# A change to a kernel

A Trainium2 kernel in raw Bass. Each change is traced through the code before it is run; then its result is given, and at the end why.

## The inputs

From the reference program:

~~~python
D_MODEL = 1024
BATCH = 1
SEQ = 256
DEPTH = 2
HEAD_DIM = 64
NA_HEADS = 8
DIFF_HEADS = 4
GQA_Q_HEADS = 8
GQA_KV_HEADS = 2
BRANCH_WIDTH = 512
N_BRANCHES = 3
D_FF = 2816
GRID_W = 64
NA_WIN_ROWS = 8
NA_WIN_COLS = 16
WINDOW = 128
BLOCK = 128
T5_BUCKETS = 32
T5_MAX_DIST = 128
T5_HEADS = DIFF_HEADS + GQA_Q_HEADS
NEG_INF = -1e30
EPS = 1e-6
PROJ_SPLITS = (
    NA_HEADS * HEAD_DIM, NA_HEADS * HEAD_DIM, NA_HEADS * HEAD_DIM,
    DIFF_HEADS * 2 * HEAD_DIM, DIFF_HEADS * 2 * HEAD_DIM, DIFF_HEADS * 2 * HEAD_DIM,
    GQA_Q_HEADS * HEAD_DIM, GQA_KV_HEADS * HEAD_DIM, GQA_KV_HEADS * HEAD_DIM,
)
W_IN_COLS = sum(PROJ_SPLITS)
PROJ_OFFSETS = tuple(sum(PROJ_SPLITS[:i + 1]) for i in range(len(PROJ_SPLITS) - 1))
DEPTH_2 = 1
CTX_LEN = 256
ATTN_HEADS = 8
ATTN_KV_HEADS = 2
GQA_GROUP = ATTN_HEADS // ATTN_KV_HEADS
RET_HEADS = 4
RET_QK_DIM = 64
RET_V_DIM = 128
ATTN_WIDTH = ATTN_HEADS * HEAD_DIM
RET_WIDTH = RET_HEADS * RET_V_DIM
PROJ_DIM = sum(PROJ_SIZES)
def setup_inputs(seed=0):
    out = dict(first_inputs(seed))
    for name, value in second_inputs(seed + 1).items():
        if name != "x":
            out[name + "_2"] = value
    return out
def setup_inputs(seed=0):
    import zlib
    import numpy as np
    out = dict(_drawn_inputs(seed))
    spreads = {}
    factors = {'b_gate': 8.0,
     'na_rpb': 3.671,
     'diff_subln_g': 3.543,
     'gqa_sink': 8.0,
     'b_ada_2': 5.007,
     'norm1_g_2': 3.627,
     'attn_q_norm_2': 8.0,
     'attn_k_norm_2': 8.0,
     'ret_gn_g_2': 5.542,
     'ret_gn_b_2': 8.0,
     'norm2_g_2': 3.077,
     'moe_b_grp_2': 8.0,
     'moe_b_exp_2': 7.673}
    for name, (base, spread) in spreads.items():
        noise = np.random.default_rng([zlib.crc32(name.encode()), seed]).standard_normal(out[name].shape)
        drawn = base * np.exp(spread * noise) if base else spread * noise
        out[name] = jnp.asarray(drawn.astype(out[name].dtype))
    for name, factor in factors.items():
        out[name] = (out[name] * factor).astype(out[name].dtype)
    return out
~~~

## The kernel

This version passes the check below. Parts that the changes do not touch are left out, as marked.

~~~python
import math
from contextlib import ExitStack
import numpy as np
import concourse.bass as bass
from concourse import mybir
ALU = mybir.AluOpType
ACT = mybir.ActivationFunctionType
F32 = mybir.dt.float32
FR = mybir.dt.float32r
U32 = mybir.dt.uint32
I32 = mybir.dt.int32
AX = mybir.AxisListType
P = 128
T = 256
TT = T // P
D = 1024
KD = D // P
# ... lines 18 to 20 left out
HD = 64
# ... lines 22 to 61 left out
        at, n = CONST[name]
# ... lines 63 to 71 left out
    row, col = (t // 64).astype(np.float32), (t % 64).astype(np.float32)
# ... lines 73 to 116 left out
    same = [a for a in range(u) if ada_buffer(a) == ada_buffer(u)]
    return same[-1] if same else None
LATE_BLOCK, LATE_TURNS = 1, 2
STORE_AT, T5_AT, NA_AT = 20, 23, (28, 33)
def bias_tables(l, i, b):
    if i or not 3 <= b < FF_BLOCKS:
        return []
# ... lines 124 to 129 stand in the diff
        plan.extend([(kind, key, c, 0), (kind, key, c, 1)])
    def ffn(key):
        for b in range(FF_BLOCKS + 1):
            if b < FF_BLOCKS:
                add("ffn_gate", key, b)
                add("ffn_up", key, b)
            if b:
                add("ffn_down", key, b - 1)
    for l in range(DEPTH):
# ... lines 139 to 149 stand in the diff
        ffn((l, 1))
    for c in range(9):
        add("w_in2", 0, c)
    plan.extend(("w_out2", 0, c, half) for half in range(2) for c in range(4))
    for pair in range(BLOCKS // 2):
# ... lines 155 to 169 left out
    def step(self, k=1):
        self.n += k
        return self.n - 1
def build(nc, I, out):
    ctx = ExitStack()
    with ctx:
        def sb(name, shape, dt=F32):
            return ctx.enter_context(nc.sbuf_tensor(name, shape, dt))
        def ev(name):
            return ctx.enter_context(nc.semaphore(name))
        ps = ctx.enter_context(nc.psum_tensor("ps", [P, 8, 512], F32))
# ... lines 181 to 186 left out
        mT = sb("mT", [P, KD, T])
        rs = sb("rs", [P, T])
# ... lines 189 to 191 left out
        ones = sb("ones", [P, P])
        vec = sb("vec", [P, 256])
        eps = sb("eps", [P, 1])
# ... lines 195 to 202 left out
        subg = sb("subg", [P, 2])
# ... lines 204 to 235 left out
        V, QK, yT, gT, Z, T5, S, PT, hh = zone(
# ... lines 237 to 256 left out
        flat = lambda a: a.rearrange("p a b -> p (a b)")
# ... lines 258 to 260 left out
        ctok = flat(yT[:, 0:8, :]).rearrange("p (a n) -> p a n", a=TT)
        otok = flat(mT[:, :, :]).rearrange("p (a n) -> p a n", a=TT)
        vrow = PT[:, 0, 0:256].rearrange("p (a n) -> p a n", a=2)
        padt = PT[:, 0, 256:384]
        lamrow = flat(T5[:, :, :])[:, 512:1024]
        lamprod = flat(T5[:, :, :])[:, 1024:1280]
        t5row = flat(T5[:, :, :])[0:12, 0:512]
        bucket = flat(T5[:, :, :])[0:32, 1280:1792]
        ada_row = PT[:, 1, :].rearrange("p (a n) -> p a n", a=2)
        cT, hcT = gT[:, 0:8, :], gT[:, 8:16, :]
        Dm = gT[:, :, :].rearrange("p (h k) t -> p h k t", h=4)
        VR = flat(T5[:, :, :])[:, 0:2048].rearrange("p (a n) -> p a n", a=4)
        VA = flat(V[:, :, :])[:, 0:512].rearrange("p (a n) -> p a n", a=4)
        raw = flat(Z[:, :, :]).rearrange("p (a n) -> p a n", a=6)
        WG = PT[:, 0, :].rearrange("p (k n) -> p k n", k=KD)
        tmpD = flat(mT[:, :, :])[:, 0:512]
        earlier, slot_no = moe_const[:, 0:P], moe_const[:, P:3 * P]
# ... lines 278 to 288 left out
        ident, anti = const("ident"), const("anti")
# ... lines 290 to 300 left out
        pair_used = ev("pair_used")
# ... lines 302 to 304 left out
        gate_scaled = ev("gate_scaled")
# ... lines 306 to 309 left out
        work_ready = ev("work_ready")
        work_free = ev("work_free")
# ... lines 312 to 314 left out
        rms = ev("rms_ready")
        h_ready = ev("normed_ready")
        sg_ready = ev("silu_ready")
        smax = ev("row_max_ready")
        qk_ready = ev("scores_ready")
# ... lines 320 to 325 stand in the diff
        n_ready = ev("head_norm_ready")
        hid_ready = ev("hidden_ready")
        order = ev("dve_order")
        setup = ev("setup_ready")
# ... lines 330 to 406 left out
        def _(sp):
# ... lines 408 to 414 left out
            def later_loads():
                sp.dma_start(C[:, P:CONST_KEPT], I["consts"][:, P:CONST_KEPT]).then_inc(loads, 16)
                sp.dma_start(PT[0:12, 1, :], I["consts"][0:12, CONST_KEPT + 512:CONST_N]).then_inc(loads, 16)
# ... lines 418 to 522 left out
        def _(pe):
# ... lines 524 to 526 left out
            def mm(o, lhsT, rhs, start, stop, then=None, **kw):
                ins = nc.tensor.matmul(o, lhsT, rhs, start=start, stop=stop, skip_group_check=True, **kw)
                if then is not None:
                    ins.then_inc(then, 1)
                elif st["pairs"]:
                    ins.then_inc(pair_used, st["pairs"])
                    st["pairs"] = 0
                elif st["ada"]:
                    ins.then_inc(ada_used, st["ada"])
                    st["ada"] = 0
                elif st["plain"]:
                    ins.then_inc(plain_used, st["plain"])
                    st["plain"] = 0
                return ins
# ... lines 541 to 544 left out
            def begin():
                if turns.n >= WORK:
                    pe.wait_ge(work_free, turns.n - WORK + 1)
                return ps[:, turns.bank(), :]
            def dve_did(n):
                pe.wait_ge(work_free, n + 1)
            def take(kind):
                i = st["taken"]
                assert plan[i][0] == kind, (plan[i], kind)
                st["taken"] += 1
                if i in split_no:
                    n = split_no[i]
                    pe.wait_ge(low_ready, n + 1)
                    return split_place(n)[0:2]
                tile, loaded, count = piece_place(i)
                pe.wait_ge(loaded, count)
                return tile
# ... lines 562 to 602 left out
            def bias(l, i, b):
# ... lines 604 to 635 left out
            def late_vectors():
# ... lines 637 to 639 left out
                nc.tensor.transpose(bank[:, 128:128 + VEC_B], vrow[0:VEC_B, 1, :],
                                    ident[0:VEC_B, 0:VEC_B]).then_inc(work_ready, 1)
# ... lines 642 to 645 left out
            def ffn(l, i):
                for b in range(FF_BLOCKS + 1):
                    if b < FF_BLOCKS:
                        two_tiles("ffn_gate", begin(), h_wait=b == 0, then=work_ready)
# ... lines 650 to 658 left out
                    if ada_unit(l, i, b) is not None:
# ... lines 660 to 662 left out
                    if ada_unit(l, i, b - 1) is not None:
                        ada_columns(ada_unit(l, i, b - 1))
                    bias(l, i, b)
# ... lines 666 to 678 left out
            bank = begin()
            nc.tensor.transpose(bank[:, 0:48], vrow[0:48, 0, :], ident[0:48, 0:48]).then_inc(work_ready, 1)
            turns.step()
            pe.wait_ge(xload, due(xload, 16))
            for b in range(4):
                bank = begin()
                for f in range(2):
                    for tt in range(TT):
                        k = 2 * b + f
                        ins = nc.tensor.transpose(bank[:, f * T + tt * P:f * T + (tt + 1) * P],
                                                  xtok[:, tt, k * P:(k + 1) * P], ident)
# ... lines 690 to 692 left out
            for l in range(DEPTH):
                ffn(l, 0)
                proj = {}
                for c in range(15):
                    bank = begin()
# ... lines 698 to 713 left out
                    proj[c] = turns.step()
                    if c == 0:
                        squares_by_strip()
                    if c == 1:
# ... lines 718 to 742 stand in the diff
                        w = take("w_gate")
                        for f in range(2):
                            for j in range(4):
                                last = i % 2 == 1 and j == 3
                                mm3(ps[:, m % 2, f * T:(f + 1) * T], at(w, j * 256 + f * P),
# ... lines 748 to 804 stand in the diff
                        for f in range(2):
                            for j in range(4):
                                k = 4 * half + j
                                if c == 0 and f == 0:
                                    pe.wait_ge(m_ready, due(m_ready))
                                mm(ps[:, c, f * T:(f + 1) * T], w[:, j * 256 + f * P:j * 256 + (f + 1) * P],
                                   mT[:, k, :], half + f + j == 0, k == KD - 1,
# ... lines 812 to 816 left out
            for b in range(4):
                bank = begin()
                for f in range(2):
                    for tt in range(TT):
                        k = 2 * b + f
                        ins = nc.tensor.transpose(bank[:, f * T + tt * P:f * T + (tt + 1) * P],
                                                  ctok[:, tt, k * P:(k + 1) * P], ident)
                ins.then_inc(work_ready, 1)
                turns.step()
            bank = begin()
# ... lines 827 to 852 left out
            def side(kind, piece):
                n = 512 if piece in (0, 1, 4, 5) else 256
                if kind == "ss":
                    pe.wait_ge(sq_ready, due(sq_ready))
                    bank = begin()
                    mm(bank[:, 0:n], const("head_ones"), S[:, piece % 2, 0:n], True, True, then=work_ready)
                else:
                    if piece <= 3:
                        pe.wait_ge(n_ready, due(n_ready))
                    else:
                        dve_did(idx[piece])
# ... lines 864 to 882 left out
            t_idx, pv_idx = {}, {}
            dve_did(turns.n - 1)
            for s in range(19):
                if s < 16:
                    h, q = s // 2, s % 2
                    base = (h % 2) * 64
                    kt_ = 4 if h % 2 == h // 4 else 6
# ... lines 890 to 894 left out
                    base = (r % 2) * 64
# ... lines 896 to 915 left out
                if 0 <= u < 16:
                    h, q = u // 2, u % 2
                    ob = (h % 2) * 64
# ... lines 919 to 935 left out
            def logits_and_squares(b):
                if b == 0:
                    pe.wait_ge(wg_ready, 1)
                    pe.wait_ge(work_free, turns.n)
# ... lines 940 to 1053 left out
            def experts(first, last):
                x_idx = gather(first // QUAD)
                y_idx = None
                for pair in range(first // 2, last // 2):
# ... lines 1058 to 1064 left out
                    t_idx = turn_hidden()
# ... lines 1066 to 1107 left out
        def _(act):
# ... lines 1109 to 1111 left out
            def look():
                act.wait_ge(work_ready, turns.n + 1)
                return ps[:, turns.bank(), :]
            def halves(free=0):
                while may_split(st["split"], st["used"], free):
# ... lines 1117 to 1122 left out
                    nc.scalar.activation(high, W[:, i % RAW, :], ACT.Copy).then_inc(high_ready, 1)
# ... lines 1124 to 1127 left out
            def round_and_square(gain, early=False, ahead=False):
                for b in range(4):
                    act.wait_ge(x_tiles, due(x_tiles))
                    for k in (2 * b, 2 * b + 1):
                        nc.scalar.activation(hh[:, k, :], xT[:, k, :], ACT.Copy, scale=gain(k)).then_inc(norm_h, 1)
# ... lines 1133 to 1139 left out
            def strips_out():
                act.wait_ge(sum_ready, due(sum_ready))
                nc.scalar.activation(rs[:, :], ps[:, 0, 0:T], ACT.Copy).then_inc(part_ready, 1)
            def root():
                act.wait_ge(sum_ready, due(sum_ready))
                nc.scalar.activation(rs[:, :], ps[:, 1, 0:T], ACT.Sqrt, bias=eps[:, :], scale=1.0 / (32 * D))\
                    .then_inc(rms, 1)
            def norm(src, last=False, rs_free=0):
                for b in range(4):
                    act.wait_ge(x_tiles, due(x_tiles))
                    nc.scalar.activation(mT[:, 2 * b:2 * b + 2, :], src[:, 2 * b:2 * b + 2, :], ACT.Square).then_inc(sq_ready, 1)
# ... lines 1151 to 1155 left out
                if rs_free:
                    act.wait_ge(work_free, rs_free)
                nc.scalar.activation(rs[:, :], bank[:, 0:T], ACT.Sqrt, bias=eps[:, :], scale=1.0 / D).then_inc(rms, 1)
                turns.step()
            def set_up():
# ... lines 1161 to 1164 left out
                nc.scalar.activation(lf[:, :], dect[:, :], ACT.Ln, bias=1.0).then_inc(act_setup, 1)
                nc.scalar.activation(sc_[:, :, 0], cols("c"), ACT.Silu)
                nc.scalar.activation(sc_[:, :, 1], cols("c_ctx"), ACT.Silu).then_inc(act_setup, 1)
            def ffn(l, i):
                for b in range(FF_BLOCKS):
# ... lines 1170 to 1176 left out
                    act.wait_ge(work_free, turns.n + 1)
# ... lines 1178 to 1184 left out
                    turns.step((ada_unit(l, i, b) is not None) + (ada_unit(l, i, b - 1) is not None))
# ... lines 1186 to 1188 left out
                turns.step(ada_unit(l, i, FF_BLOCKS - 1) is not None)
# ... lines 1190 to 1212 left out
            for l in range(DEPTH):
# ... lines 1214 to 1216 left out
                for c in range(15):
                    used(2)
                    act.wait_ge(work_ready, turns.n + 1)
                    turns.step()
                    if c == 0:
# ... lines 1222 to 1230 stand in the diff
                        if s >= 16:
                            h = s - 16
                            for q in range(TT):
                                nc.scalar.activation(es[:, b, q:q + 1], sink[:, l * 8 + h:l * 8 + h + 1], ACT.Exp,
                                                     bias=nm[:, b, q:q + 1])
                        for q in range(TT):
                            ins = nc.scalar.activation(S[:, b, q * T:(q + 1) * T], S[:, b, q * T:(q + 1) * T], ACT.Exp,
                                                       bias=nm[:, b, q:q + 1], accum_out=sm[:, b, q:q + 1])
                        ins.then_inc(exps, 1)
                        if s % 2 == 1:
                            act.wait_ge(gate_scaled, due(gate_scaled))
                            for f in range(2):
                                t = s - 1 + f
                                g = gT[:, (t // 8 % 2) * 8 + t % 8, :]
# ... lines 1245 to 1266 stand in the diff
                ffn(l, 1)
            norm(xT)
            turns.step(4)
            turns.step()
            norm(xT)
            norm(cT, rs_free=turns.n)
            def evac_wait(n):
                act.wait_ge(work_free, n + 1)
            idx = {}
            def square(piece):
                n = 512 if piece in (0, 1) else 256
                evac_wait(idx[piece])
                nc.scalar.activation(S[:, piece % 2, 0:n], raw[:, piece, 0:n], ACT.Square).then_inc(sq_ready, 1)
            def side(kind, piece):
                if kind == "ss":
                    n = 512 if piece in (0, 1) else 256
                    bank = look()
                    nc.scalar.activation(PT[:, piece % 2, 0:n], bank[:, 0:n], ACT.Sqrt, bias=eps[:, :],
                                                 scale=1.0 / HD).then_inc(rms, 1)
# ... lines 1286 to 1288 left out
            for g in range(13):
                if g >= 11:
                    bank = look()
                    nc.scalar.activation(S[:, 2 + g % 2, :], bank[:, 0:512], ACT.Tanh, scale=0.5)\
# ... lines 1293 to 1299 left out
            def decay(h):
# ... lines 1301 to 1303 left out
                nc.scalar.activation(ctxd, dist, ACT.Exp, bias=lf256[:, h:h + 1], scale=lf[:, h:h + 1])
                nc.scalar.activation(tmpD.rearrange("p (a t) -> p a t", a=2), dist, ACT.Exp,
                                     bias=lf256[:, 4 + h:5 + h], scale=dect[:, 4 + h:5 + h])
                nc.scalar.activation(own, own, ACT.Exp).then_inc(dexp, 1)
            decay(0)
            for s in range(19):
                if s % 4 == 1 and s // 4 + 1 < 4:
                    decay(s // 4 + 1)
                if s < 16:
                    b = s % 4
                    act.wait_ge(smax, due(smax))
                    nc.scalar.activation(S[:, b, :], ps[:, 2 + s % 2, :], ACT.Exp, bias=nm[:, b, 0:1],
                                         accum_out=sm[:, b, 0:1]).then_inc(exps, 1)
                    turns.step()
                if 0 <= s - 1 < 16:
                    b = (s - 1) % 4
                    act.wait_ge(rc_ready, due(rc_ready))
                    nc.scalar.activation(S[:, b, :], S[:, b, :], ACT.Copy, scale=rc[:, b, 0:1]).then_inc(p_ready, 1)
# ... lines 1322 to 1326 left out
            for j in range(2):
                act.wait_ge(work_free, turns.n - 1 + j)
                nc.scalar.activation(mT[:, 4 + 2 * j:6 + 2 * j, :], mT[:, 2 * j:2 * j + 2, :], ACT.Square).then_inc(sq_ready, 1)
            for j in range(2):
                bank = look()
                nc.scalar.activation(S[:, j, :], bank[:, 0:512], ACT.Sqrt, bias=eps[:, :], scale=1.0 / P).then_inc(rms, 1)
                turns.step()
            def scaled_x(k):
                nc.scalar.activation(hT[:, k, :], xT[:, k, :], ACT.Copy, scale=G1[:, 2, k:k + 1]).then_inc(h_ready, 1)
# ... lines 1336 to 1343 left out
            nc.scalar.activation(rs[:, :], ps[:, WORK + (turns.n + 3) % WORK, 0:T], ACT.Copy).then_inc(part_ready, 1)
# ... lines 1345 to 1347 left out
            nc.scalar.activation(rstd_of[:, :], ps[:, 1, 0:TT], ACT.Sqrt, bias=eps[:, :],
                                 scale=1.0 / (32 * D)).then_inc(rms, 1)
            act.wait_ge(rtok_ready, 1)
            for j in range(4):
                bank = look()
                nc.scalar.activation(by_part(h2h, j), bank.rearrange("p (m k) -> p k m", k=KD), ACT.Copy,
                                     scale=rtok[:, j // 2:j // 2 + 1]).then_inc(norm_h, 1)
# ... lines 1355 to 1381 left out
            nc.scalar.activation(rs[:, :], ps[:, 0, 0:T], ACT.Copy).then_inc(part_ready, 1)
# ... lines 1383 to 1387 left out
            for q in range(2):
                nc.scalar.activation(otok[:, 1, q * 512:(q + 1) * 512], ps[:, WORK + 2 + q, :], ACT.Copy,
                                     scale=lamt[:, 1:2]).then_inc(otile_act, 1)
        @block.vector
        def _(dve):
# ... lines 1393 to 1396 left out
            def take():
                dve.wait_ge(work_ready, turns.n + 1)
                return ps[:, turns.bank(), :]
            def give(ins):
                ins.then_inc(work_free, 1)
                return turns.step()
            def given():
                dve.wait_ge(work_free, turns.n)
# ... lines 1405 to 1442 left out
            def norm_factor():
                dve.wait_ge(rms, due(rms))
                v.reciprocal(rstd[:, :], rs[:, :]).then_inc(rstd_ready, 1)
# ... lines 1446 to 1450 left out
            def norm(src, dst, gain, shift=None, pairs=False, last=False):
                if last:
                    dve.wait_ge(rms, due(rms))
                    v.reciprocal(rstd[:, :], rs[:, :]).then_inc(last_norm, 1)
                    dve.wait_ge(last_norm, 1)
                else:
                    take()
                    dve.wait_ge(rms, due(rms))
# ... lines 1459 to 1472 left out
            def residual(scale, waited=False):
# ... lines 1474 to 1490 left out
            def ada_columns(u):
                bank = take()
                bias = cols("b_ada")[:, 2 * u:2 * u + 2].rearrange("p (a n) -> p a n", n=1).to_broadcast([P, 2, 2])
                give(v.tensor_tensor(MOD[:, 2 * u:2 * u + 2, :], bank[:, 0:4].rearrange("p (a n) -> p a n", n=2),
                                     bias, ALU.add))
            def late_vectors():
# ... lines 1497 to 1500 left out
                for l in range(DEPTH):
                    scale = 1.0 - (0.8 - 0.6 * math.exp(-0.3 * l))
# ... lines 1503 to 1508 left out
                v.tensor_copy(rt[:, 1, 0:1], eps[:, :]).then_inc(t5r, 1)
# ... lines 1510 to 1529 left out
            def bias(l, i, b):
# ... lines 1531 to 1538 left out
            def ffn(l, i):
                for b in range(FF_BLOCKS):
# ... lines 1541 to 1560 left out
                    if ada_unit(l, i, b) is not None:
                        ada_rows(ada_unit(l, i, b))
                    if ada_unit(l, i, b - 1) is not None:
                        ada_columns(ada_unit(l, i, b - 1))
                    bias(l, i, b)
                    if b:
                        used(2)
                if ada_unit(l, i, FF_BLOCKS - 1) is not None:
                    ada_columns(ada_unit(l, i, FF_BLOCKS - 1))
                used(2)
            v.memset(ones[:, :], 1.0).then_inc(setup, 1)
            link(v.memset(padt, 0.0))
            v.memset(eps[:, :], EPS).then_inc(pad_ready, 1)
# ... lines 1574 to 1578 left out
            given()
            for b in range(4):
                bank = take()
                give(v.tensor_copy(flat(xT[:, 2 * b:2 * b + 2, :]), bank))
                given()
                v.tensor_copy(rt[:, 0, b:b + 1], eps[:, :]).then_inc(x_tiles, 1)
# ... lines 1585 to 1587 left out
            for l in range(DEPTH):
                ffn(l, 0)
                update_and_split(0.5, lambda k: col("norm_g", l * 24 + 8 + k))
                for c in range(15):
# ... lines 1592 to 1600 left out
                    if c in (4, 5, 10, 11):
                        at = (c - 4) * 256 if c < 6 else 512 + (c - 10) * 256
                        for tt in range(TT):
                            ins = v.tensor_scalar(V[:, tt, at:at + 256], bank[:, tt * 256:(tt + 1) * 256],
                                                  rstd_of[:, tt:tt + 1], None, ALU.mult)
                        give(ins)
                    elif c == 14:
                        v.tensor_tensor(QK[:, 20, :], bank[:, 0:T], rstd[:, :], ALU.mult)
                        v.tensor_tensor(QK[0:64, 21, :], bank[64:128, 0:T], rstd[0:64, :], ALU.mult)
                        v.tensor_tensor(QK[64:128, 21, :], bank[0:64, 0:T], rstd[64:128, :], ALU.mult)
                        for tt in range(TT):
                            ins = v.tensor_scalar(V[:, tt, 1024:1152], bank[:, T + tt * P:T + (tt + 1) * P],
                                                  rstd_of[:, tt:tt + 1], None, ALU.mult)
                        give(ins)
                    else:
                        tile = {0: 0, 1: 2, 2: 4, 3: 6, 6: 8, 7: 10, 8: 12, 9: 14, 12: 16, 13: 18}[c]
# ... lines 1617 to 1630 stand in the diff
                                                     ALU.max, ALU.mult).then_inc(smax, 1)
# ... lines 1632 to 1677 stand in the diff
                            dve.wait_ge(gate_done, due(gate_done))
                            v.tensor_tensor(gT[:, (branch % 2) * 8 + i - 1:(branch % 2) * 8 + i + 1, :],
                                            by_two(ps[:, (l * 12 + s // 2) % 2, :]), factor_by_two(), ALU.mult)\
                                .then_inc(gate_scaled, 1)
                        dve.wait_ge(exps, due(exps))
                        if branch == 2:
                            link(v.tensor_tensor(sm[:, b, :], sm[:, b, :], es[:, b, :], ALU.add))
                        link(v.reciprocal(rc[:, b, :], sm[:, b, :]))
                        if branch == 1 and i % 2 == 1:
                            link(v.tensor_scalar(rc[:, b, :], rc[:, b, :], neglam[:, l:l + 1], None, ALU.mult))
                        for q in range(TT):
                            part = S[:, b, q * T:(q + 1) * T]
                            if branch == 1 and i % 2 == 1:
                                ins = v.scalar_tensor_tensor(out=part, in0=part, scalar=rc[:, b, q:q + 1],
                                                             in1=S[:, b - 1, q * T:(q + 1) * T],
# ... lines 1693 to 1696 left out
                        if branch == 1 and i % 2 == 0:
                            dve.wait_ge(p_ready, l * 24 + s + 1)
                        if s % 2 == 1:
                            dve.wait_ge(gate_ready, due(gate_ready))
                            g = flat(gT[:, (branch % 2) * 8 + i - 1:(branch % 2) * 8 + i + 1, :])
# ... lines 1702 to 1709 left out
            def scaled(src, dst):
                take()
                dve.wait_ge(rms, due(rms))
                give(v.reciprocal(rstd[:, :], rs[:, :]))
                given()
# ... lines 1715 to 1717 left out
            for b in range(4):
                bank = take()
                give(v.tensor_copy(flat(cT[:, 2 * b:2 * b + 2, :]), bank))
                given()
                v.tensor_copy(rt[:, 0, b:b + 1], eps[:, :]).then_inc(x_tiles, 1)
            bank = take()
            give(v.tensor_copy(lrow[:, :], bank[0:1, 0:40]))
            given()
            v.tensor_copy(rt[:, 1, 0:1], eps[:, :]).then_inc(lrow_ready, 1)
# ... lines 1727 to 1739 left out
            def side(kind, piece):
                n = 512 if piece in (0, 1, 4, 5) else 256
                r = raw[:, piece, 0:n]
                if kind == "ss":
                    take()
                    dve.wait_ge(rms, due(rms))
# ... lines 1746 to 1800 left out
            def decay_arg(h):
# ... lines 1802 to 1805 left out
                v.tensor_tensor(own, own, PT[:, 0, :] if h == 0 else
                                          yT[:, 6:8, :].rearrange("p a t -> p (a t)"), ALU.add).then_inc(dpart, 1)
# ... lines 1808 to 1813 left out
            for s in range(19):
# ... lines 1815 to 1818 left out
                if s < 16:
# ... lines 1820 to 1827 left out
                    v.tensor_copy(rt[:, 2, 0:1], eps[:, :]).then_inc(ret_a, 1)
                if 0 <= s - 1 < 16:
                    b = (s - 1) % 4
                    dve.wait_ge(exps, due(exps))
                    v.reciprocal(rc[:, b, 0:1], sm[:, b, 0:1]).then_inc(rc_ready, 1)
# ... lines 1833 to 1837 left out
                if 0 <= u < 16:
                    h, q = u // 2, u % 2
                    ob = (h % 2) * 64
# ... lines 1841 to 1843 left out
            for j in range(2):
                v.tensor_copy(flat(mT[:, 2 * j:2 * j + 2, :]), ps[:, j, :]).then_inc(gn_ready, 1)
# ... lines 1846 to 1850 left out
            for j in range(2):
                take()
                dve.wait_ge(rms, due(rms))
# ... lines 1854 to 1860 left out
                for h in (2 * j, 2 * j + 1):
                    v.tensor_tensor(yT[:, 4 + h, :], mT[:, h, :], QK[:, 14 + h, :], ALU.mult).then_inc(m_ready, 1)
# ... lines 1863 to 1876 left out
            dve.wait_ge(rms, due(rms))
            v.reciprocal(rtok[:, :], rstd_of[:, :]).then_inc(rtok_ready, 1)
# ... lines 1879 to 1972 left out
            def block_table():
# ... lines 1974 to 1982 left out
                v.tensor_copy(rt[:, 3, 0:1], eps[:, :]).then_inc(table_ready, 1)
# ... lines 1984 to 2039 left out
            def experts(first, last):
# ... lines 2041 to 2046 left out
                for pair in range(first // 2, last // 2):
# ... lines 2048 to 2055 left out
                    v.tensor_tensor(hidE[:, :].rearrange("p (k m) -> p m k", k=HIDDEN), by_row(sgE[:, :]),
                                    by_row(bank), ALU.mult).then_inc(work_free, 2)
# ... lines 2058 to 2089 left out
            v.reciprocal(lamt[:, 0:TT], rstd_of[:, :]).then_inc(last_norm, 1)
# ... lines 2091 to 2118 left out
~~~

## The check

Each version is built for the chip and then run in the instruction-level simulator with its race detector on. The run must end, and the outputs must be finite and agree with the reference within bounds. A version can fail by a data race, a semaphore race, a deadlock, NaN or inf, wrong values, a read of memory that it has not written, or a refusal by the build. The simulator fills memory that was never written with NaN and refuses most reads of bytes that still belong to an earlier tile.

## Change 1, to the kernel above

~~~diff
--- before.py
+++ after.py
@@ -124,6 +124,18 @@
     tables = [("t5", h) for h in range(12)] + [("na", h) for h in range(NA_H)]
     at = 3 * (b - 3)
     return [t for t in tables[at:at + 3] if l == 0 or t[0] == "na"]
+MIX_STEPS = 37
+NORM_SUMS, NORM_SPREAD = 18, 20
+QK_BANK, TURN_BANK, PV_BANK, MERGE_BANK = 2, 4, 5, 6
+def merged_tile(s):
+    j = s - 12 if s < NORM_SPREAD else s - 13
+    return j if 0 <= j < 24 and s != NORM_SPREAD else None
+def turned_head(s):
+    u = s - 1
+    return u if 0 <= u < 24 and (u // 8 != 1 or u % 2 == 1) else None
+def value_heads(s):
+    u = s - 2
+    return u if 0 <= u < 24 and u % 2 == 1 else None
 def stream_plan():
     plan = []
     def add(kind, key, c):
@@ -139,11 +151,11 @@
         ffn((l, 0))
         for c in range(15):
             add("w_in", l, c)
-        for s in range(36):
+        for s in range(MIX_STEPS):
             if s < 24:
                 plan.append(("w_gate", l, s // 2, s % 2))
-            j = s - 12
-            if 0 <= j < 24 and j % 2 == 0:
+            j = merged_tile(s)
+            if j is not None and j % 2 == 0:
                 plan.append(("w_branch", l, j // 2, 0))
         for c in range(4):
             add("w_o", l, c)
@@ -320,6 +332,18 @@
         rc_ready = ev("row_sum_inverted")
         exps = ev("exp_ready")
         p_ready = ev("probs_ready")
+        qk_first = ev("first_block_scores_ready")
+        qk_free = ev("first_block_scores_read")
+        turned = ev("probs_turned")
+        pt_ready = ev("turned_probs_copied")
+        pv_ready = ev("head_outputs_ready")
+        pv_free = ev("head_outputs_copied")
+        merge_ready = ev("branch_product_ready")
+        merge_free = ev("branch_product_read")
+        dn_sums = ev("head_sums_ready")
+        dn_root = ev("head_roots_ready")
+        dn_factor = ev("head_factors_ready")
+        dn_spread = ev("head_factors_spread")
         gate_ready = ev("tanh_ready")
         yn_ready = ev("diff_norm_ready")
         m_ready = ev("merged_ready")
@@ -718,25 +742,45 @@
                         squares_of_strips()
                     if c == 2:
                         turn_factor(l)
-                t_idx, pv_idx = {}, {}
                 chunk = {}
-                for s in range(36):
+                def scores(s):
+                    branch = s // 8
+                    if s % 8 == 0:
+                        dve_did(proj[{0: 3, 1: 9, 2: 14}[branch]])
+                    pe.wait_ge(qk_free, 24 * l + s)
+                    for q in range(TT):
+                        for e in range(2):
+                            i = s % 8 + e
+                            if branch == 0:
+                                qt_, kt_ = i // 2, 4 + i // 2
+                            elif branch == 1:
+                                qt_, kt_ = 8 + i // 2, 12 + i // 2
+                            else:
+                                qt_, kt_ = 16 + i // 2, 20 if i % 2 == i // 4 else 21
+                            mm(ps[:, QK_BANK + e, q * T:(q + 1) * T], QK[e * 64:e * 64 + 64, qt_, q * P:(q + 1) * P],
+                               QK[e * 64:e * 64 + 64, kt_, :], True, True, then=qk_first if q else None)
+                def head_values(u):
+                    branch, i = u // 8, u % 8
+                    if i <= 1:
+                        dve_did(proj[{0: 5, 1: 11, 2: 14}[branch]])
+                    pe.wait_ge(pt_ready, 20 * l + (u + 1 if branch == 0 else 8 + i // 2 + 1 if branch == 1 else u - 3))
+                    pe.wait_ge(pv_free, 12 * l + u // 2)
+                    if u + 2 == NORM_SUMS + 1:
+                        pe.wait_ge(dn_root, l + 1)
+                    for k in range(2):
+                        if branch == 1:
+                            mm(ps[:, PV_BANK, 0:T], V[:, k, 512 + (i // 2) * P:512 + (i // 2 + 1) * P],
+                               PT[:, 1, k * T:(k + 1) * T], k == 0, k == 1, then=pv_ready if k else None)
+                            continue
+                        for e in range(2):
+                            vc = (i - 1 + e) * 64 if branch == 0 else 1024 + (i // 4) * 64
+                            mm(ps[e * 64:e * 64 + 64, PV_BANK, 0:T], V[:, k, vc:vc + 64], PT[:, e, k * T:(k + 1) * T],
+                               k == 0, k == 1, then=pv_ready if k and e else None)
+                for s in range(MIX_STEPS):
                     if s < 24:
-                        branch, i = s // 8, s % 8
-                        if i == 0:
-                            dve_did(proj[{0: 3, 1: 9, 2: 14}[branch]])
-                        if branch == 0:
-                            base, qt_, kt_ = (i % 2) * 64, i // 2, 4 + i // 2
-                        elif branch == 1:
-                            base, qt_, kt_ = (i % 2) * 64, 8 + i // 2, 12 + i // 2
-                        else:
-                            base = (i % 2) * 64
-                            qt_, kt_ = 16 + i // 2, 20 if i % 2 == i // 4 else 21
-                        bank = begin()
-                        for q in range(TT):
-                            mm(bank[:, q * T:(q + 1) * T], QK[base:base + 64, qt_, q * P:(q + 1) * P],
-                               QK[base:base + 64, kt_, :], True, True, then=work_ready if q else None)
-                        turns.step()
+                        if s % 2 == 0:
+                            scores(s)
+                        i = s % 8
                         m = l * 12 + s // 2
                         if i % 2 == 0 and s >= 4:
                             pe.wait_ge(gate_scaled, m - 1)
@@ -748,57 +792,56 @@
                                     h_at(4 * (i % 2) + j), i % 2 + f + j == 0, last,
                                     then=gate_done if f and last else None)
                         done_pair()
-                    j = s - 12
-                    if 0 <= j < 24:
+                    j = merged_tile(s)
+                    if j is not None:
                         branch, i = j // 8, j % 8
                         if i == 0:
                             if branch == 1:
                                 pe.wait_ge(yn_ready, due(yn_ready, 4))
                             else:
-                                dve_did(pv_idx[8 * branch + 7])
+                                pe.wait_ge(pv_free, 12 * l + 4 * (branch + 1))
                         if i % 2 == 0:
                             chunk["b"] = take("w_branch")
-                        bank = begin()
+                        if j == 0:
+                            pe.wait_ge(work_free, turns.n)
+                        if j >= 2:
+                            pe.wait_ge(merge_free, 24 * l + j - 1)
                         for k in range(4):
-                            mm(bank[:, 0:T], chunk["b"][:, k * 256 + (i % 2) * P:k * 256 + (i % 2 + 1) * P],
-                               yT[:, branch * 4 + k, :], k == 0, k == 3, then=work_ready if k == 3 else None)
-                        turns.step()
+                            mm(ps[:, MERGE_BANK + j % 2, 0:T],
+                               chunk["b"][:, k * 256 + (i % 2) * P:k * 256 + (i % 2 + 1) * P],
+                               yT[:, branch * 4 + k, :], k == 0, k == 3, then=merge_ready if k == 3 else None)
                         if i % 2 == 1:
                             done_plain()
+                    if value_heads(s) is not None:
+                        head_values(value_heads(s))
                     u = s - 1
                     if 0 <= u < 24:
                         pe.wait_ge(p_ready, due(p_ready))
-                        if u // 8 != 1 or u % 2 == 1:
-                            bank = begin()
-                            for k in range(2):
-                                for q in range(TT):
-                                    ins = nc.tensor.transpose(bank[:, k * T + q * P:k * T + (q + 1) * P],
-                                                              S[:, u % 4, q * T + k * P:q * T + (k + 1) * P], ident)
-                            ins.then_inc(work_ready, 1)
-                            t_idx[u] = turns.step()
-                    u = s - 2
-                    if 0 <= u < 24 and (u // 8 != 1 or u % 2 == 1):
-                        branch, i = u // 8, u % 8
-                        if branch == 0:
-                            vc, M, ob = i * 64, 64, (i % 2) * 64
-                        elif branch == 1:
-                            vc, M, ob = 512 + (i // 2) * P, P, 0
+                    if turned_head(s) is not None:
+                        if u == 0:
+                            pe.wait_ge(work_free, turns.n)
                         else:
-                            vc, M, ob = 1024 + (i // 4) * 64, 64, (i % 2) * 64
-                        dve_did(t_idx[u])
-                        if i <= 1:
-                            dve_did(proj[{0: 5, 1: 11, 2: 14}[branch]])
-                        bank = begin()
+                            pe.wait_ge(pt_ready, due(pt_ready))
                         for k in range(2):
-                            mm(bank[ob:ob + M, 0:T], V[:, k, vc:vc + M], PT[:, u % 2, k * T:(k + 1) * T],
-                               k == 0, k == 1, then=work_ready if k else None)
-                        pv_idx[u] = turns.step()
-                    if s == 18:
+                            for q in range(TT):
+                                ins = nc.tensor.transpose(ps[:, TURN_BANK, k * T + q * P:k * T + (q + 1) * P],
+                                                          S[:, u % 4, q * T + k * P:q * T + (k + 1) * P], ident)
+                        ins.then_inc(turned, 1)
+                    if s == NORM_SUMS:
                         pe.wait_ge(sq_ready, due(sq_ready))
-                        for j in range(2):
-                            bank = begin()
-                            mm(bank[:, 0:512], ones[:, :], QK[:, 2 * j:2 * j + 2, :], True, True, then=work_ready)
-                            turns.step()
+                        for h in range(4):
+                            mm(ps[h * 32:h * 32 + 32, PV_BANK, 0:T], ones[:, 0:32], QK[:, h, :], True, True,
+                               then=dn_sums if h == 3 else None)
+                    if s == NORM_SPREAD:
+                        pe.wait_ge(dn_factor, l + 1)
+                        pe.wait_ge(pv_free, 12 * l + 9)
+                        pe.wait_ge(merge_free, 24 * l + 8)
+                        for f in range(2):
+                            for bank in (PV_BANK, MERGE_BANK):
+                                h = f + 2 * (bank == MERGE_BANK)
+                                mm(ps[:, bank, f * T:(f + 1) * T], ones[h * 32:h * 32 + 1, :],
+                                   QK[h * 32:h * 32 + 1, 5, :], f == 0, f == 1, then=dn_spread if f else None)
+                pe.wait_ge(pt_ready, due(pt_ready))
                 for c in range(4):
                     for half in range(2):
                         w = take("w_o")
@@ -1222,9 +1265,8 @@
                         strips_out()
                     if c == 1:
                         root()
-                for s in range(36):
+                for s in range(MIX_STEPS):
                     if s < 24:
-                        turns.step()
                         b = s % 4
                         used(1)
                         act.wait_ge(smax, due(smax))
@@ -1245,22 +1287,17 @@
                                 ins = nc.scalar.activation(g, g, ACT.Tanh, bias=bgh[:, l * 24 + t:l * 24 + t + 1],
                                                            scale=0.5)
                             ins.then_inc(gate_ready, 1)
-                    if 0 <= s - 12 < 24:
-                        turns.step()
-                    u = s - 1
-                    if 0 <= u < 24 and (u // 8 != 1 or u % 2 == 1):
-                        turns.step()
-                    u = s - 2
-                    if 0 <= u < 24 and (u // 8 != 1 or u % 2 == 1):
-                        turns.step()
-                    if s == 18:
-                        act.wait_ge(work_free, turns.n)
+                    if s == NORM_SUMS:
+                        act.wait_ge(pv_free, 12 * l + 8)
                         nc.scalar.activation(QK[:, 0:4, :], yT[:, 4:8, :], ACT.Square).then_inc(sq_ready, 1)
-                        for j in range(2):
-                            bank = look()
-                            nc.scalar.activation(QK[:, 4 + 2 * j:6 + 2 * j, :], bank[:, 0:512], ACT.Sqrt,
-                                                         bias=eps[:, :], scale=1.0 / P).then_inc(rms, 1)
-                            turns.step()
+                    if turned_head(s) is not None:
+                        act.wait_ge(turned, due(turned))
+                        nc.scalar.activation(PT[:, turned_head(s) % 2, :], ps[:, TURN_BANK, :], ACT.Copy)\
+                            .then_inc(pt_ready, 1)
+                    if s == NORM_SUMS:
+                        act.wait_ge(dn_sums, due(dn_sums))
+                        nc.scalar.activation(QK[:, 5, :], ps[:, PV_BANK, 0:T], ACT.Sqrt, bias=eps[:, :],
+                                             scale=1.0 / P).then_inc(dn_root, 1)
                 round_and_square(lambda k: col("norm_g", l * 24 + 16 + k), ahead=True)
                 if l + 1 < DEPTH:
                     load_na_bias(l + 1)
@@ -1617,14 +1654,16 @@
                         scale = HD ** -0.5 if c in (0, 1, 6, 7, 12, 13) else 1.0
                         give(v.scalar_tensor_tensor(out=QK[:, tile:tile + 2, :], in0=by_two(bank), scalar=scale,
                                                     in1=factor_by_two(), op0=ALU.mult, op1=ALU.mult))
-                for s in range(36):
+                for s in range(MIX_STEPS):
                     if s < 24:
                         branch, i, b = s // 8, s % 8, s % 4
-                        bank = take()
+                        dve.wait_ge(qk_first, due(qk_first))
+                        bank = ps[:, QK_BANK + s % 2, :]
                         table_b = Z[:, i, :] if branch == 0 else T5[:, i // 2 if branch == 1 else 4 + i, :]
                         v.tensor_tensor(S[:, b, 0:T], bank[:, 0:T], table_b[:, P:3 * P], ALU.add)
-                        give(v.tensor_tensor(S[:, b, T:2 * T], bank[:, T:2 * T], table_b[:, 0:2 * P], ALU.add))
-                        given()
+                        v.tensor_tensor(S[:, b, T:2 * T], bank[:, T:2 * T], table_b[:, 0:2 * P], ALU.add)\
+                            .then_inc(qk_free, 1)
+                        dve.wait_ge(qk_free, due(qk_free))
                         link(v.tensor_reduce(mx[:, b, :], S[:, b, :].rearrange("p (a n) -> p a n", a=2), AX.X, ALU.max))
                         if branch == 2:
                             v.tensor_scalar(nm[:, b, :], mx[:, b, :], sink[:, l * 8 + i:l * 8 + i + 1], -1.0,
@@ -1632,46 +1671,37 @@
                         else:
                             v.tensor_scalar(nm[:, b, :], mx[:, b, :], -1.0, None, ALU.mult).then_inc(smax, 1)
                         used(1)
-                    j = s - 12
-                    if 0 <= j < 24:
+                    j = merged_tile(s)
+                    if j is not None:
                         branch, i = j // 8, j % 8
-                        bank = take()
+                        dve.wait_ge(merge_ready, due(merge_ready))
+                        bank = ps[:, MERGE_BANK + j % 2, :]
                         g = gT[:, (branch % 2) * 8 + i, :]
                         if branch == 0:
-                            give(v.tensor_tensor(mT[:, i, :], bank[:, 0:T], g, ALU.mult))
+                            v.tensor_tensor(mT[:, i, :], bank[:, 0:T], g, ALU.mult).then_inc(merge_free, 1)
+                            dve.wait_ge(merge_free, due(merge_free))
                         else:
-                            give(v.tensor_tensor(rs[:, :], bank[:, 0:T], g, ALU.mult))
-                            given()
+                            v.tensor_tensor(rs[:, :], bank[:, 0:T], g, ALU.mult).then_inc(merge_free, 1)
+                            dve.wait_ge(merge_free, due(merge_free))
                             ins = v.tensor_tensor(mT[:, i, :], mT[:, i, :], rs[:, :], ALU.add)
                             if branch == 2:
                                 ins.then_inc(m_ready, 1)
                                 dve.wait_ge(m_ready, due(m_ready))
                             else:
                                 link(ins)
-                    u = s - 1
-                    if 0 <= u < 24 and (u // 8 != 1 or u % 2 == 1):
-                        bank = take()
-                        give(v.tensor_copy(PT[:, u % 2, :], bank))
-                    u = s - 2
-                    if 0 <= u < 24 and (u // 8 != 1 or u % 2 == 1):
-                        branch, i = u // 8, u % 8
-                        bank = take()
-                        if branch == 1:
-                            give(v.tensor_copy(yT[:, 4 + i // 2, :], bank[:, 0:T]))
-                        else:
-                            ob = (i % 2) * 64
-                            give(v.tensor_copy(yT[ob:ob + 64, branch * 4 + i // 2, :], bank[ob:ob + 64, 0:T]))
-                    if s == 18:
-                        for j in range(2):
-                            take()
-                            dve.wait_ge(rms, due(rms))
-                            r2 = flat(QK[:, 4 + 2 * j:6 + 2 * j, :])
-                            give(v.reciprocal(r2, r2))
-                            given()
-                            for h in (2 * j, 2 * j + 1):
-                                v.scalar_tensor_tensor(
-                                    out=yT[:, 4 + h, :], in0=yT[:, 4 + h, :], scalar=subg[:, l:l + 1],
-                                    in1=QK[:, 4 + h, :], op0=ALU.mult, op1=ALU.mult).then_inc(yn_ready, 1)
+                    u = value_heads(s)
+                    if u is not None:
+                        dve.wait_ge(pv_ready, due(pv_ready))
+                        v.tensor_copy(yT[:, u // 2, :], ps[:, PV_BANK, 0:T]).then_inc(pv_free, 1)
+                    if s == NORM_SUMS + 1:
+                        dve.wait_ge(dn_root, due(dn_root))
+                        v.reciprocal(QK[:, 5, :], QK[:, 5, :]).then_inc(dn_factor, 1)
+                    if s == NORM_SPREAD:
+                        dve.wait_ge(dn_spread, due(dn_spread, 2))
+                        for h in range(4):
+                            v.scalar_tensor_tensor(out=yT[:, 4 + h, :], in0=yT[:, 4 + h, :], scalar=subg[:, l:l + 1],
+                                                   in1=ps[:, PV_BANK if h < 2 else MERGE_BANK, h % 2 * T:(h % 2 + 1) * T],
+                                                   op0=ALU.mult, op1=ALU.mult).then_inc(yn_ready, 1)
                     if s < 24:
                         branch, i, b = s // 8, s % 8, s % 4
                         if s % 2 == 1:
~~~

### Trace

1. The hunks, in order.
- Constants: `MIX_STEPS = 37`, fixed banks 2 and 3 (scores), 4 (turns), 5 (PV), 6 and 7 (merge); helpers `merged_tile`, `turned_head`, `value_heads`.
- Plan: `w_branch` follows `merged_tile`.
- Twelve new semaphores.
- PE: scores two heads at a time into banks 2 and 3; merge, PV, turns and norm sums on fixed banks.
- ACT: `turns.step()` calls go; ACT now copies PT and takes one root into `QK[:, 5, :]`.
- DVE: `take`/`give` become fixed banks and own semaphores; PT copies go; norm spread over banks 5 and 6.

2. Helpers. s=12..19 gives j=0..7; s=20 gives None; s=21 gives 8; s=36 gives 23. All 24 tiles appear. `turned_head`: u=0..7, 9, 11, 13, 15, 16..23, that is 20 turns. `value_heads`: odd u, 12 per layer. The counts 20*l, 12*l and 24*l match. The plan loop and the PE both take `w_gate` before `w_branch` in each step, so the take order agrees.

3. Does the rotation stay consistent? PE, ACT and DVE all stop stepping `turns` in the mix: PE lost every `begin`/`step` there, DVE every `take`/`give`, ACT every `turns.step`. All three resume on the same number. `gate_done` still uses banks 0 and 1, and `WORK` appears as the base in `ps[:, WORK + ...% WORK, 0:T]`. Later code reads `ps[:, 2 + s % 2, :]` for scores, so banks outside the rotation ring are already used by index. The definition of WORK is left out; `begin` waits on `turns.n - WORK + 1`, and banks 0 and 1 lie outside, so the ring is presumably 2..7.

4. First use of each bank after the ring, layer l.
- Scores, s=0: `dve_did(proj[3])` only covers `work_free` up to projection 3, the fourth of 15 turns. Banks 2 and 3 may still hold c=11..14 results. Is this covered? PE program order puts the scores after the 15 projections are issued, but the DVE reads of the last projections can still be pending. With a six-bank ring, the last six projections c=9..14 occupy all six banks. The PE waited in `begin` at c=14 for the turn six earlier, so c=8 is freed, not c=9..14. `pe.wait_ge(qk_free, 24 * l + s)` at l=0, s=0 is a wait for 0.
- So does anything else make PE wait? `take("w_gate")` comes after `scores(0)`. The unprinted lines 698 to 713 and `turn_factor` at c=2 come before `proj[14] = turns.step()`. Nothing printed stands between `proj[14] = turns.step()` and the first `mm` into bank 2, except `dve_did(proj[3])` and the `qk_free` wait.

5. Bank 2 by number. Let the projection c have turn n0+c and bank 2+(n0+c)%6. Whatever n0 is, one of c=9..14 sits in bank 2 and another in bank 3. The DVE reads each with `give(...)` from a `bank`, and the release is `work_free`. PE at `scores(0)` has observed `work_free` only through c=8 (from `begin` at c=14). Each projection is many matmuls on PE, so DVE is often close behind, but c=14 in particular is read by five DVE instructions after its last matmul.

6. Does n0 rescue it? If banks 2 and 3 held c=9 and c=10, the reads would still be unordered against PE, because only c≤8 is known. With WORK = 6 the overlap exists for any phase. Were WORK smaller, the ring base would be higher: `ps[:, WORK + (turns.n + 3) % WORK, 0:T]` has bank index WORK + something below WORK, so with 8 banks WORK must be at most 4.

7. That corrects steps 3 to 5. The base equals WORK, so WORK = 4 and the ring is banks 4..7, if `turns.bank()` follows that form; the later `ps[:, WORK + 2 + q, :]` also fits 6 and 7. Banks 0..3 are then outside the ring. Banks 2 and 3 are free of projections. Their other users include the FFN-down accumulation, in left-out lines, and `ps[:, c, ...]` for `w_o`, c=0..3.

8. Banks 2 and 3 at s=0 against earlier users. FFN residual banks 0..3 are read by DVE in `update_and_split` before DVE takes any projection. `dve_did(proj[3])` means DVE gave c=3, issued after those reads; DVE is a FIFO queue. Closed. For l=1 the `w_o` banks are read before the next FFN. Closed the same way.

9. Ring banks 4..7 at their first mix use.
- Bank 4: u=0 at s=1, `pe.wait_ge(work_free, turns.n)`: every ring turn has been read.
- Bank 5: `head_values(1)` at s=3, after that wait in PE order.
- Banks 6 and 7: j=0 has its own full wait.
All closed.

10. Scores reuse. At s=2, `qk_free >= 24*l+2` means both heads read. DVE's `qk_first` wait: each pair increments twice, e=0 then e=1 at q=1. Head s waits for s+1. MMs complete in order. However at e=0 the q=1 matmul signals bank 2 while PE writes bank 3: different banks. Both `q=0` and `q=1` use start=True in one bank; disjoint columns, no accumulation across them. Row groups: e=0 uses partitions 0..63 into bank 2, e=1 uses 64..127 into bank 3. Different row tiles, different banks, closed by `QK_BANK + e`. For branch 2, `kt_ = 20 if i % 2 == i // 4 else 21`: i=0 gives 20, i=1 gives 21, as in the removed lines; the partitions hold.

11. `mm` with `then=None` flushes `st["pairs"]`/`st["plain"]` onto the next unsignalled matmul. At `done_plain` this next is still a later PE matmul, so release is conservative.

12. Turns on bank 4. For u>0 PE waits `pt_ready` via `due(pt_ready)`; the end has one more `due`. Per layer: 19 in the loop plus 1, total 20, so the running count matches. ACT waits `turned` due, copies into `PT[:, u % 2]`. PT reuse: at u=2 (s=3) ACT overwrites PT[0], last read by `head_values(1)` at s=3. PE order within step 3: head_values(1) precedes transposes of u=2, and `turned` comes from those later matmuls, which complete after. u=3 likewise. In branch 1 every turned head is odd, so PT[1] is rewritten: u=11 at s=12, while `head_values(9)` is at s=11. Closed.

13. `head_values` counts. u=1: pt_ready 2. u=9: i=1, 8+0+1=9. u=15: 12. u=17: 14. u=23: 20. All correct. At branch 0, e=1 uses PT[:,1] with vc=i*64, head i. PV writes e=0 at partitions 0..63 and e=1 at 64..127 of bank 5, interleaved k: quadrants 0 and 1 against 2 and 3, so `start` clears separately. `pv_free` 12*l+u//2: u=1 waits 0, u=3 waits 1.

14. ACT deadlock trial at s=18: `pv_free >= 12l+8` needs u=15, which PE does at s=17. DVE does u=15 at s=17 before the s<24 wait on exps. Then ACT squares yT 4..7 and writes QK 0..3. Branch 0 scores reading QK 0..3 finished long before. PE at s=18 turns u=17 first, ACT copies, then PE waits `sq_ready`. ACT squares before its turn wait, so nothing cycles. At s=18 PE's merge j=6 needs merge_free from DVE j=4 at s=16. PE's `p_ready` for u=17 comes from DVE at the end of s=17, with gate exchange as before.

15. Norm sums into bank 5 at s=18: are u=15's reads finished? `sq_ready` follows ACT's pv_free wait. Four column tiles, `ones[:,0:32]`, one per quadrant, separate clears. Then `u + 2 == NORM_SUMS + 1`: u=17 at s=19 waits `dn_root`. Good. `QK[:, 5, :]` is a branch 0 key tile, dead by then. DVE reciprocal at s=19 waits `dn_root`.

16. Spread at s=20: PE waits dn_factor, pv_free 12l+9 (u=17, DVE at s=19 before the reciprocal) and merge_free 24l+8 (j=7). K=1 matmuls at partitions h*32 of `ones` and QK tile 5, legal bases 0/32/64/96. f=0 has `start` and f=1 has start False into other columns, same bank: bits cleared by f=0, so it overwrites, in TensorE writes. Bank 5: h=0, 1 (rows 0 and 32); bank 6: h=2, 3. Different row tiles, same bank: f=0 with row 0, then f=1 with row 32 into bank 5, with only the bank 6 matmul (row 64) between. The Trainium skill's PSUM page says different row tiles cannot access one PSUM bank at the same time, and software must synchronise them.

17. Is there such a synchronisation? The loop order is bank 5 row 0, bank 6 row 64, bank 5 row 32, bank 6 row 96, and no semaphore wait separates f=0 from f=1. On the chip the concurrency of row tiles makes this risky. Whether the simulator flags two PE writes in issue order is open; TensorE matmuls start and complete in program order and a race detector looks for unordered accesses between engines. The columns are disjoint. The likelihood of a detected race is modest.

18. Does the interleaved start/stop matter? Written bits: bank 5 f=0 clears all, sets columns 0..255; f=1 finds clear bits and overwrites. Values are rstd broadcast. DVE waits `dn_spread` due 2; the increments come at f=1 from both banks, and both MMs follow f=0. Total 2 per layer.

19. Bank reuse after spread. PE at s=20 after merges: j None. At s=21 `merge_free` for j=8 waits 24l+7, already true; bank 6 is j=8. DVE's read of the spread in bank 6 must precede: branch 1, i=0 waits `yn_ready` due 4, incremented by those DVE reads. Bank 5 next: `head_values(19)` at s=21 comes after the merge in PE order. Closed. Merges of branch 0 at s=12..19 read yT 0..3; branch 2's PV writes `yT[:, 8+]`. Fine.

20. Read-after-write in DVE: yT rows 4..7 updates are in place on separate tiles; reads by PE wait `yn_ready`. The QK[:,5] reciprocal is not read by DVE. `merge_free` waits precede `rs` use, as `given()` did.

21. Next ring use after the mix: `pe.wait_ge(pt_ready, ...)`, then `w_o` into banks 0..3 and after that FFN `begin()` in 4..7. That `begin` only checks old `work_free`. Bank 5 last read: DVE u=23 at s=25. Banks 6 and 7: merges j=22, 23 are followed by `m_ready`, which PE waits for at c=0. Bank 4: the `pt_ready` wait. Banks 2 and 3: scores read long before. The `m_ready` increments come after DVE reads of 5. Closed.

22. PT, S and `rms` counts: the removed `rms` increments and waits go in pairs, ACT two and DVE two. ACT writing PT formerly DVE's: the `ada_row`/`vrow` PT uses by DVE or SP that come before the mix are ordered by p_ready. At layer 1, PT rewriting follows PE reads of layer 0. FFN code using PT is left out.

23. Weighing: counts and reuse close. The riskiest new access is the spread at s=20, two row tiles writing one bank with only PE order, where program-order completion is what closes it; next is bank 2 at s=0, closed by `dve_did(proj[3])`. The forecast is a pass, with a bank conflict as the remaining risk.

Verdict before the run: it passes the check (chance of passing: 73 in 100).

### Result

The version failed with a data race.

~~~text
PsumBankConflict: PSUM bank conflict (core 0): PE WRITE(ps) and the earlier PE WRITE(ps) both use PSUM bank 5, partitions 0-31, and nothing orders them: the earlier instruction is PE instruction #3113 and engine PE is only synchronized with PE instructions through #3080. PSUM collision: two Tensor Engine matmuls from different row tiles (stationary operands at SBUF partitions 0 and 32, tiling mode 32x128) write the same PSUM bank quadrant (partitions 0-127 and 0-127) without ordering. The PE array runs different row tiles of one tiling mode concurrently; on trn2 this is NRT error 1004 (PSUM_COLLISION) at 4 or more fp32 columns per matmul and silently wrong sums at 1-2 columns.
Prior Instruction I-5616 :  PE Matmult wait:S[branch_product_read]>=8 out=[dt.float32@ps_set+2560:[[4096, 128], [1, 256]]] in=[dt.float32@QK_set+1280:[[5632, 1], [1, 256]], dt.float32@ones_set:[[128, 1], [1, 128]]] start_tensor_calc=True stop_tensor_calc=False tile_size=(32, 128) tile_position=(0, 0)  update:S[pair_used]++1
Current Instruction I-5618 :  PE Matmult out=[dt.float32@ps_set+2816:[[4096, 128], [1, 256]]] in=[dt.float32@QK_set+181504:[[5632, 1], [1, 256]], dt.float32@ones_set+4096:[[128, 1], [1, 128]]] start_tensor_calc=False stop_tensor_calc=True tile_size=(32, 128) tile_position=(32, 0)  update:S[head_factors_spread]++1
~~~

## Trying a fix

Step 16 found it: #3113, reported with bank 5 and positions (0, 0) and (32, 0), is its f=0 matmul for h=0, against f=1 for h=1. Bank 6 repeats it with rows 64 and 96. A wait on f=0's completion before f=1 is needed.

~~~diff
--- before.py
+++ after.py
@@ -838,8 +838,11 @@
                         pe.wait_ge(merge_free, 24 * l + 8)
                         for f in range(2):
+                            if f:
+                                pe.wait_ge(dn_spread, 3 * l + 1)
                             for bank in (PV_BANK, MERGE_BANK):
                                 h = f + 2 * (bank == MERGE_BANK)
                                 mm(ps[:, bank, f * T:(f + 1) * T], ones[h * 32:h * 32 + 1, :],
-                                   QK[h * 32:h * 32 + 1, 5, :], f == 0, f == 1, then=dn_spread if f else None)
+                                   QK[h * 32:h * 32 + 1, 5, :], f == 0, f == 1,
+                                   then=dn_spread if f or bank == MERGE_BANK else None)
                 pe.wait_ge(pt_ready, due(pt_ready))
                 for c in range(4):
@@ -1698,5 +1701,5 @@
                         v.reciprocal(QK[:, 5, :], QK[:, 5, :]).then_inc(dn_factor, 1)
                     if s == NORM_SPREAD:
-                        dve.wait_ge(dn_spread, due(dn_spread, 2))
+                        dve.wait_ge(dn_spread, due(dn_spread, 3))
                         for h in range(4):
                             v.scalar_tensor_tensor(out=yT[:, 4 + h, :], in0=yT[:, 4 + h, :], scalar=subg[:, l:l + 1],
~~~

The bank 6 matmul of f=0 is issued after the bank 5 one and completes after it, so its increment covers both before either second row tile starts. Each layer now adds three: PE waits for 3*l+1 and DVE for 3*(l+1). The bank 5 matmul still carries `pair_used`. The remaining risks are a detector that wants a signal from each row tile, and a fault that the first one hid. A pass is likely. Chance of passing: 84 in 100.

The patched version passed the check.

The pass confirms that waiting for the f=0 pair before f=1 removes the reported conflict. The patch cures the fault and adds only one wait. It gives up the overlap of the two f=0 matmuls with the two f=1 matmuls. A bank for each row tile would also separate them. Bank 6's clash was not tested alone, and the patched version was not run on a chip.

## Why change 1 failed

Two matmuls from different row tiles of one tiling mode that write one PSUM bank and quadrant need a wait or an explicit drain between them; the Trainium skill's PSUM page leaves that order to software. It measured error 1004 at 4 or more fp32 columns; each of these writes 256, so the same error is to be expected on a chip.

Before the change the norm sums used all 128 partitions of `ones[:, :]`, and each wrote its own `begin()` bank, so no two row tiles met in one bank.

The trace in hindsight. Step 16 found the exact pair and the right rule. Step 17 then let it go. It took program order of start and completion as enough, and supposed that a race detector looks only between engines.

Program order of start and end does not stop two row tiles from running together, and the run reported a conflict between two PE writes. The printed loop has no wait between `f == 0` and `f == 1`, which was enough to decide it.

Step 17's remark that "The columns are disjoint" does not help, since the guard is by bank and quadrant. Step 23's claim that program-order completion "closes" the access is the same error. Step 18's value argument also rests on the two writes not colliding. Steps 3 to 6 assumed a six-bank ring, which step 7 corrected.

To carry over. When a change issues matmuls of one tiling mode whose stationary operands start at different partition groups (here 0, 32, 64, 96), check that no two of them from different groups write the same PSUM bank and quadrant without a wait or an explicit drain between; TensorE queue order and disjoint columns do not suffice.
